# A change to a kernel

A Trainium2 kernel in raw Bass. Each change is traced through the code before it is run; then its result is given, and at the end why.

## The inputs

From the reference program:

~~~python
D_MODEL = 2048
BATCH = 1
SEQ = 256
DEPTH = 1
RET_HEADS = 4
RET_HEAD_DIM = 256
RET_WIDTH = RET_HEADS * RET_HEAD_DIM
RET_CHUNK = 128
RET_ROPE_THETA = 10000.0
MOBA_HEADS = 8
MOBA_HEAD_DIM = 128
MOBA_WIDTH = MOBA_HEADS * MOBA_HEAD_DIM
MOBA_BLOCK = 256
MOBA_TOPK = 3
MOBA_Q_CHUNK = 64
ROPE_THETA = 500000.0
ROT_DIM = MOBA_HEAD_DIM // 4
D_FF = 5632
CONV_WIDTH = 3
EPS = 1e-6
IN_SIZES = (RET_WIDTH, RET_WIDTH, RET_WIDTH, RET_WIDTH,
            MOBA_WIDTH, MOBA_WIDTH, MOBA_WIDTH,
            D_MODEL, D_MODEL)
IN_TOTAL = sum(IN_SIZES)
BRANCH_WIDTH = 1024
N_BRANCH = 3
A_HEADS = 8
A_KV_HEADS = 2
A_HEAD_DIM = 128
A_WIDTH = A_HEADS * A_HEAD_DIM
IDX_HEADS = 16
IDX_DIM = 64
TOPK_MAX = 256
IDX_SCALE = (IDX_DIM ** -0.5) * (IDX_HEADS ** -0.5)
A_SCALE = A_HEAD_DIM ** -0.5
B_HEADS = 8
B_Q_RANK = 512
B_KV_RANK = 256
B_NOPE = 128
B_ROPE = 64
B_QK_DIM = B_NOPE + B_ROPE
B_V = 128
B_WIDTH = B_HEADS * B_V
B_SCALE = B_QK_DIM ** -0.5
ROPE_THETA_2 = 10000.0
def setup_inputs(seed=0):
    out = dict(first_inputs(seed))
    for name, value in second_inputs(seed + 1).items():
        if name != "x":
            out[name + "_2"] = value
    return out
def setup_inputs(seed=0):
    import zlib
    import numpy as np
    out = dict(_drawn_inputs(seed))
    spreads = {}
    factors = {'ret_norm_w': 3.061,
     'conv_b': 6.304,
     'norm_g_2': 5.932,
     'mem_norm_g_2': 8.0,
     'a_q_norm_g_2': 8.0,
     'a_k_norm_g_2': 8.0,
     'b_q_lat_norm_g_2': 8.0,
     'b_kv_lat_norm_g_2': 8.0,
     'b_q_norm_g_2': 8.0,
     'b_k_norm_g_2': 8.0,
     'c_q_norm_g_2': 8.0,
     'c_k_norm_g_2': 8.0}
    for name, (base, spread) in spreads.items():
        noise = np.random.default_rng([zlib.crc32(name.encode()), seed]).standard_normal(out[name].shape)
        drawn = base * np.exp(spread * noise) if base else spread * noise
        out[name] = __import__('jax').numpy.asarray(drawn.astype(out[name].dtype))
    for name, factor in factors.items():
        out[name] = (out[name] * factor).astype(out[name].dtype)
    return out
~~~

## The kernel

This version passes the check below. Parts that the changes do not touch are left out, as marked.

~~~python
from contextlib import ExitStack
import concourse.bass as bass
import numpy as np
from concourse import mybir
F32 = mybir.dt.float32
F32R = mybir.dt.float32r
I32 = mybir.dt.int32
ALU = mybir.AluOpType
ACT = mybir.ActivationFunctionType
AX_X = mybir.AxisListType.X
ds = bass.ds
P = 128
D = 2048
S = 256
T = S // P
FF = 5632
CH = 512
GK = 2
# ... lines 19 to 24 left out
W = 1024
NCH = D // CH
GD = KT // GK
GW = W // P // GK
# ... lines 29 to 49 left out
MOBA0, RET0, C0, A0, B0, HEADS = 0, 8, 12, 16, 24, 28
PAR = {}
# ... lines 52 to 62 left out
def make_constants():
# ... lines 64 to 72 left out
    for h in range(4):
        lg = np.log1p(-np.exp2(-5.0 - h))
        own = np.where(tri, np.exp(lg * np.maximum(i[:, None] - i[None, :], 0)), 0)
        across = np.exp(lg * (i[:, None] + 1.0)) * np.exp(lg * (P - 1.0 - i[None, :]))
        decay[:, h] = np.concatenate([own.T, across.T, own.T], 1) / 16.0
# ... lines 78 to 101 left out
class At:
    def __init__(self, base, i=0, per=0):
        self.base, self.i, self.per = base, i, per
    def count(self, k=0):
        return self.base + k + self.i * self.per if self.per else self.base + k
    def slot(self, k):
        return (self.base + k) % RING
    def turn(self, k):
        n = (self.base + k) // RING
        return n + self.i * (self.per // RING) if self.per else n
class Chain:
    def __init__(self, wait, sem):
        self.wait, self.sem, self.total, self.k, self.i, self.per = wait, sem, 0, 0, 0, 0
    def link(self, ins):
        self.k += 1
        ins.then_inc(self.sem, 1)
# ... lines 118 to 123 stand in the diff
def build(nc, x_in, mem_in, w_stream, params, final_w, pos_pack, constants, out):
    with ExitStack() as ctx:
        def sem(name):
            return ctx.enter_context(nc.semaphore(name))
        START = DMA_SCRATCH + P
# ... lines 129 to 133 left out
        def sb(name, shape, dt, at):
            return nc.alloc_sbuf_tensor_at(name, shape, dt, offset=at)
        KB = 1024
        at_x, at_ht, at_pa, at_pb, at_u2 = take(16 * KB), take(32 * KB), take(36 * KB), take(16 * KB), take(16 * KB)
        at_u0, at_u1 = take(16 * KB), take(16 * KB)
        X = sb("X", [P, T, D], F32, at_x)
        HT = sb("HT", [P, KT, 2, S], F32R, at_ht)
# ... lines 141 to 144 left out
        MEMR = sb("MEMR", [P, T, D], F32, at_pa + 16 * KB)
# ... lines 146 to 148 left out
        MERGED = {"merged1": sb("MERGED1", [P, T, D], F32, at_pb), "merged2": sb("MERGED2", [P, T, D], F32, at_pa + 20 * KB)}
        at_sgx = take(16 * KB)
# ... lines 151 to 153 left out
        U = [sb("U0", [P, 8, 2, S], F32R, at_u0), sb("U1", [P, 8, 2, S], F32R, at_u1),
             sb("U2", [P, 8, 2, S], F32R, at_u2)]
        ACTT = sb("ACTT", [P, FT, 2, S], F32R, at_u0)
        FINALW = sb("FINALW", [P, D], F32, at_u0 + 8 * KB)
        FU = sb("FU", [P, FT, S + 2], F32, at_u1)
        FC = sb("FC", [P, FT, S], F32, at_u1 + 4160)
        FY = sb("FY", [P, 2, S], F32, at_u1 + 4160 + 4 * KB)
        FA = sb("FA", [P, FT, S], F32, at_pa + 16 * KB)
        FP = sb("FP", [P, FT, S], F32, at_pa + 20 * KB)
        DECAY = sb("DECAY", [P, 4, CAUS], F32, at_u2 + 8 * KB)
# ... lines 164 to 167 left out
        LATT = sb("LATT", [P, 6, 2, S], F32R, at_sgx + 4 * KB)
        SG = {"merge_moba": sb("SG_MOBA", [P, T, CH], F32, at_u2), "merge_c": sb("SG_C", [P, T, CH], F32, at_u2 + 12 * KB),
              "merge_a": sb("SG_A", [P, T, CH], F32, at_pa + 12 * KB)}
        TMP = sb("TMP", [P, T, CH], F32, at_pa + 16 * KB)
        SQQ = sb("SQQ", [P, T, 1536], F32, at_x)
        SQK = sb("SQK", [P, T, 8, P], F32, at_pa + 12 * KB)
        QK = sb("QK", [P, 2, T, 256], F32, at_x)
        QKT = sb("QKT", [P, 2, 2, S], F32, at_x + 4 * KB)
        SC = sb("SC", [P, 512], F32, at_x + 8 * KB)
        PR = sb("PR", [P, 512], F32, at_x + 10 * KB)
        PT = sb("PT", [P, 512], F32, at_x + 12 * KB)
        OF = sb("OF", [P, T, 256], F32, at_x + 14 * KB)
        VH = sb("VH", [P, 2, T, P], F32, at_u2 + 14 * KB)
        POSB = sb("POSB", [P, POSN], I32, at_u2 + 4 * KB)
        ANG = sb("ANG", [P, 2, T, 32], F32, at_u1)
        ANGI = sb("ANGI", [P, T * 32], I32, at_u1 + KB)
        BN = sb("BN", [P, 2, 2, T, P], F32, at_x)
# ... lines 185 to 190 stand in the diff
        BOF = sb("BOF", [P, 2, T, P], F32, at_sgx + 14 * KB)
        DI = sb("DI", [P, 8, P], I32, at_x)
        OH = sb("OH", [P, 2, 8, P], F32R, at_x + 4 * KB)
        BE = sb("BE", [64, 8, P], F32, at_x + 12 * KB)
        RAW = sb("RAW", [P, RING, GK, CH], F32, take(16 * KB))
        WH = sb("WH", [P, RING, GK, CH], F32R, take(16 * KB))
        WL = sb("WL", [P, RING, GK, CH], F32R, take(16 * KB))
# ... lines 198 to 205 left out
        MSC = sb("MSC", [P, T, NCH], F32, take(32))
        MST = sb("MST", [P, 2, T, 8], F32, take(128))
# ... lines 208 to 212 left out
        assert cursor[0] <= nc.sbuf_usable_end
# ... lines 214 to 219 left out
        def par(name, k=0, n=1):
            o = k + PAR[name][0]
            return PARAM[:, ds(o, n)]
        def gate_chunk(col):
            return SGX[:, ds(col * T, T * CH)].rearrange("p (t n) -> p t n", t=T)
        ident = con("ident")
# ... lines 226 to 266 left out
        qk_fixed = sem("qk_fixed")
        qk_tr = sem("qk_tr")
        qkt_ready = sem("qkt_ready")
# ... lines 270 to 282 left out
        head_out = sem("head_out")
# ... lines 284 to 323 left out
        block = ctx.enter_context(nc.Block())
        MOBA = dict(d=[128], causal=True, dv=128, scale=128 ** -0.5, u=1)
        RET = dict(d=[128, 128], causal=True, dv=256, scale=None, u=0)
# ... lines 327 to 361 left out
        def _(pool):
# ... lines 363 to 365 left out
            ch = Chain(hold, pool_chain)
# ... lines 367 to 404 left out
            with pool.Fori(0, 4) as h:
# ... lines 406 to 408 left out
                for a in range(2):
# ... lines 410 to 418 left out
                    if a:
                        ins.then_inc(qk_fixed, 1)
# ... lines 421 to 440 left out
            with pool.Fori(0, 4) as h:
# ... lines 442 to 447 left out
                pool.tensor_tensor(f, f, MS[:, 0:4].unsqueeze(2).broadcast_to([P, 4, 256]), ALU.mult).then_inc(qk_fixed, 1)
            ch.leave(4)
            hold(prod_free, 2 + PROD0["b_proj"])
            hold(head_out, C0 + 4 + 1)
            link(pool.tensor_copy(QK[:, 1, :, 0:64], PAC[:, 7, :, IK]))
            pool.tensor_copy(QK[:, 1, :, 64:P], PAC[:, 7, :, IK]).then_inc(idx_fixed, 1)
            with pool.Fori(0, 2) as i:
# ... lines 455 to 469 left out
            with pool.Fori(0, 2) as kv:
                for r in range(4):
                    hold(qk_tr, At(A0 + r, kv, 4).count(1))
# ... lines 473 to 476 left out
                    pool.tensor_tensor(QK[:, 0, :, 0:P], q, MST[:, 0, :, ds(kv * 4 + r, 1)].broadcast_to([P, T, P]),
                                       ALU.mult).then_inc(qk_fixed, 1)
# ... lines 479 to 484 left out
            with pool.Fori(0, 4) as i:
                ch.enter(i, 1 + 1 + 5)
                hold(qk_tr, At(B0, i, 1).count(1))
# ... lines 488 to 490 left out
                pool.tensor_tensor(BN[:, 0].rearrange("p r t d -> p t r d"), q[:, :, :, 0:P],
                                   q_rms.broadcast_to([P, T, 2, P]), ALU.mult)
                pool.tensor_tensor(BR[:, 0], q[:, :, :, P:192], q_rms.broadcast_to([P, T, 2, 64]), ALU.mult)
                pool.tensor_tensor(BN[:, 1].rearrange("p r t d -> p t r d"), k[:, :, :, 0:P],
                                   k_rms.broadcast_to([P, T, 2, P]), ALU.mult)
                link(pool.tensor_tensor(BR[:, 1], PB[:, :, PB_KPE].unsqueeze(2).broadcast_to([P, T, 2, 64]),
                                        k_rms.broadcast_to([P, T, 2, 64]), ALU.mult))
                f = BR[:].rearrange("p a t r d -> p a (t r) d")
                gains = par("brope", 0, 128).rearrange("p (a d) -> p a d", a=2).unsqueeze(2).broadcast_to([P, 2, T * 2, 64])
                link(pool.tensor_tensor(f, f, gains, ALU.mult))
                x = BR[:].rearrange("p a t r d -> p (a t) r d")
                cos, sin = [ROPE[:, n].rearrange("p a t d -> p (a t) d").unsqueeze(2).broadcast_to([P, 2 * T, 2, 32]) for n in range(2)]
                t1, t2 = [tile[:, 0:256].rearrange("p (n r d) -> p n r d", n=2 * T, r=2) for tile in (JK, BTMP)]
                rotate(x[:, :, :, 0:32], x[:, :, :, 32:64], cos, sin, t1, t2, qk_fixed)
            ch.leave(4)
        @block.tensor
        def _(pe):
            def group(g, j, body):
# ... lines 509 to 523 left out
            def product(g, n, j, nq, left, steps=None, before=None, cols=CH):
                pe.wait_ge(prod_free, n.count(1))
                for q in range(nq):
# ... lines 527 to 529 left out
                    if steps:
                        steps(j + q)
            def products(name, parts, i, steps=None, before=None):
                per = sum(nq for nq, _ in parts)
                j = 0
                for m, (nq, left) in enumerate(parts):
                    g, n = At(GROUP0[name], i, per), At(PROD0[name] + m, i, len(parts))
                    product(g, n, j, nq, left, (lambda p: steps(i, p)) if steps else None, before)
                    j += nq
            def product_loop(name, iters, parts, steps=None, first=0):
                with pe.Fori(first, iters) as i:
                    products(name, parts, i, steps)
            def straight(name, count, nq, left, steps=None, before=None):
                for m in range(count):
                    product(At(GROUP0[name]), At(PROD0[name] + m), m * nq, nq, left, steps, before)
            def transposes(name, src, ks):
                for k in ks:
# ... lines 547 to 549 left out
                    for t in range(T):
                        ins = pe.transpose(PS[:, 4 + at % 4, t * P:(t + 1) * P], src[:, t, k * P:(k + 1) * P], ident)
# ... lines 552 to 560 left out
            def head_transpose(br, H, parts):
                pe.wait_ge(qk_fixed, H.count(1))
                pe.wait_ge(head_out, H.count(1))
# ... lines 564 to 568 left out
                ins.then_inc(qk_tr, 1)
            def head_scores(br, H):
                pe.wait_ge(qkt_ready, H.count(1))
# ... lines 572 to 596 left out
            def moba_output(H, M, r):
                pe.wait_ge(v_copied, M.count(1))
                pe.wait_ge(head_out, H.count(1))
# ... lines 600 to 622 left out
            pe.sem_inc(qk_tr, 1)
# ... lines 624 to 658 left out
            def moba_step(i, p):
                for r in range(2):
                    H = At(MOBA0 + r, i, 2)
                    if p - 8 * r == 3:
                        pe.wait_ge(qk_tr, H.count(2))
                        pe.sem_inc(qkt_ready, 1)
# ... lines 665 to 687 left out
            pe.wait_ge(head_out, RET0 + 4 + 1)
            def up_steps(name, chunks_before):
                def steps(p):
                    if merged_tiles(p):
                        if name == "merged1":
                            pe.wait_ge(bias_copied, NBIAS + 1)
                        pe.wait_ge(merged_ready, chunks_before + p // GW)
                        transposes(name, MERGED[name], merged_tiles(p))
                return steps
            def out_steps(name, chunks_before):
                def steps(p):
# ... lines 699 to 706 left out
            steps, before = out_steps("merged1", 0)
# ... lines 708 to 790 left out
            def index_step(_, p):
                if p % 2 and p // 2 < PAIRS:
                    pe.wait_ge(idx_fixed, p // 2 + 2)
                    if p == 1:
                        for t in range(T):
                            pe.transpose(PS[:, 5, t * P:(t + 1) * P], QK[:, 1, t, 0:P], ident)
                    for t in range(T):
                        ins = pe.transpose(PS[:, 4, t * P:(t + 1) * P], QK[:, 0, t, 0:P], ident)
                    ins.then_inc(idx_tr, 1)
                elif p % 2 == 0 and 0 < p // 2 <= PAIRS:
# ... lines 801 to 808 left out
            products("b_proj", [(GD, HT)] * 3, 0, index_step)
# ... lines 810 to 819 left out
            products("gates_b0", [(GD, HT)], 0, latent_tiles)
            pe.wait_ge(tr_lo, TR["lat"] + 6)
            product_loop("merge_c", 2, [(GD, HT), (GW, U[0])] * 2, a_step)
# ... lines 823 to 827 left out
            def pair_transpose(H):
                pe.wait_ge(qk_fixed, H.count(1))
                pe.wait_ge(head_out, H.count(1))
                for a in range(2):
                    for r in range(2):
                        for t in range(T):
                            pe.transpose(PS[:, 4 + a, r * S + t * P:r * S + (t + 1) * P], BN[:, a, r, t, :], ident)
                for a in range(2):
                    for t in range(T):
                        ins = pe.transpose(PS[:, 6, a * S + t * P:a * S + (t + 1) * P],
                                           BR[:, a, t].rearrange("p r d -> p (r d)"), ident)
# ... lines 839 to 844 stand in the diff
                        pe.matmul(PS[:, 6 + r, cols[t]], BQT[:, r, t * P:(t + 1) * P], BQT[:, 2 + r, 0:(t + 1) * P],
                                  start=t == 0, stop=False, skip_group_check=True)
                for t in range(T):
                    for r in range(2):
                        d = slice(64 * r, 64 * r + 64)
                        ins = pe.matmul(PS[:, 6 + r, cols[t]], BQT[d, 4, t * P:(t + 1) * P], BQT[d, 5, 0:(t + 1) * P],
                                        start=False, stop=t == T - 1, skip_group_check=True)
                ins.then_inc(scores, 1)
            def pair_probs(H):
                pe.wait_ge(probs, H.count(1))
                for r in range(2):
                    for b in range(3):
                        ins = pe.transpose(PS[:, 4 + r, b * P:(b + 1) * P], BPR[:, r, b * P:(b + 1) * P], ident)
# ... lines 858 to 867 left out
            def pair_output(H):
                pe.wait_ge(o_rows, H.count(1))
                for r in range(2):
                    for t in range(T):
                        ins = pe.transpose(PS[:, 7, r * S + t * P:r * S + (t + 1) * P], BOF[:, r, t, :], ident)
# ... lines 873 to 890 stand in the diff
            steps, before = out_steps("merged2", NCH)
            straight("out2", NCH - 1, GD, HT, steps, before)
            g, n = At(GROUP0["out2"]), At(PROD0["out2"] + NCH - 1)
            pe.wait_ge(prod_free, n.count(1))
# ... lines 895 to 909 left out
        @block.scalar
        def _(act):
            ch = Chain(act.wait_ge, act_chain)
            link = ch.link
            def split(g, j):
                act.wait_ge(raw_landed[g.slot(j)], g.turn(j) * 16 + 16)
                if g.per or g.base + j >= RING:
                    act.wait_ge(group_used, g.count(j + 1 - RING))
                act.activation(WH[:, g.slot(j)], RAW[:, g.slot(j)], ACT.Copy).then_inc(hi_split, 1)
            def evacuate(n, end, dst):
                act.wait_ge(group_used, end)
                pair = 2 * (n.base % 2)
                act.activation(dst, PS[:, pair:pair + 2, :], ACT.Copy).then_inc(prod_free, 1)
            def evacuations(name, g, i, p, per_iter, dst, func=ACT.Copy, x_scale=False):
                if p % GD == GD - 1:
# ... lines 925 to 928 left out
                    o = dst(i * (per_iter * CH) + c * CH if n.per else c * CH)
# ... lines 930 to 933 left out
            def scaled_by_x(o, pair, func):
                for t in range(T):
                    ins = act.activation(o[:, t], PS[:, pair + t, :], func, scale=XR[:, t:t + 1])
# ... lines 937 to 954 left out
            def transposed(name, dst, ks, gain):
                for k in ks:
                    at = TR[name] + k
                    act.wait_ge(tr_done, at + 1)
                    act.activation(dst[:, k, 0, :], PS[:, 4 + at % 4, 0:S], ACT.Copy,
                                   scale=par(gain, k) if gain else 1.0).then_inc(tr_hi, 1)
            def head_transpose(br, H, gains, parts=2):
                act.wait_ge(qk_tr, H.count(2))
                for a in range(parts):
                    whole = len(set(br["d"])) == 1 and not gains
                    for c, n in enumerate([P] if whole else br["d"]):
                        w = S * len(br["d"]) if whole else S
                        dst = QKT[:, a].rearrange("p c s -> p (c s)")[0:n, c * S:c * S + w]
                        ins = act.activation(dst, PS[0:n, 4 + a, c * S:c * S + w], ACT.Copy,
                                             scale=par(gains[a], c) if gains and c < PAR[gains[a]][1] else 1.0)
                ins.then_inc(qkt_ready, 1)
# ... lines 971 to 976 left out
            def head_probs(br, H):
                act.wait_ge(pt_done, H.count(1))
                n = CAUS if br["causal"] else 512
                act.activation(PT[:, 0:n], PS[:, 7, 0:n], ACT.Copy).then_inc(pt_ready, 1)
            def head_output(br, H, h):
# ... lines 982 to 984 left out
                for c in range(nd):
                    dst = U[br["u"]][:, ds(h * nd + c, 1), 0, :]
                    ins = act.activation(dst, PS[:, bank:bank + 1, c * S:(c + 1) * S], ACT.Copy,
                                         scale=par("ret", h * nd + c) if br is RET else 1.0)
# ... lines 989 to 1008 left out
            act.activation(WH[:, 0, 0], RAW[:, 0, 0], ACT.Copy).then_inc(half_split, 1)
            act.activation(WH[:, 0, 1], RAW[:, 0, 1], ACT.Copy).then_inc(hi_split, 1)
# ... lines 1011 to 1017 left out
            for p in range(GD - 1, 2 * GD):
# ... lines 1019 to 1025 left out
                if p in (GD, GD + 1):
# ... lines 1027 to 1030 left out
                    ins = act.activation(JUNK[:, t, :], X[:, t, :], ACT.Square, scale=D ** -0.5, accum_out=XR[:, t:t + 1])
                    if t:
                        ins.then_inc(norm_ms, 1)
                if p in (GD + 3, 2 * GD - 1):
# ... lines 1035 to 1037 left out
                    scaled_by_x(MQKV[:, :, c * CH:(c + 1) * CH], 2 * c, ACT.Copy).then_inc(prod_free, 1)
            act.wait_ge(par_loaded, 16)
            act.activation(REL[:, 0, :], par("rel", 0, 32), ACT.Copy).then_inc(rel_hi, 1)
            act.wait_ge(ang_ready, 1)
            act.wait_ge(tables_loaded, 16)
            for a in range(2):
                act.activation(ROPE[:, 1, a], ANG[:, 0], ACT.Sin)
                ins = act.activation(ROPE[:, 0, a], ANG[:, 1], ACT.Sin, scale=-1.0, bias=con("hpi"))
            ins.then_inc(rope_ready, 1)
            project("moba_proj", 3, lambda c: MQKV[:, :, ds(c, CH)], first=1)
            def moba_step(i, p):
                for r in range(2):
                    st = head_steps(MOBA, At(MOBA0 + r, i, 2), At(r, i, 2), i * 2 + r, None, (None, 3, 6, 7))
                    if p - 8 * r in st:
                        st[p - 8 * r]()
# ... lines 1053 to 1062 stand in the diff
                        if steps:
                            steps(i, p)
                        b, r = p // (GD + GW), p % (GD + GW)
                        if r == GD - 1:
                            n = At(PROD0[name] + 2 * b, i, 2 * chunks)
                            act.wait_ge(group_used, g.count(p + 1))
                            act.wait_ge(prod_free, n.count(2))
                            pair = 2 * (n.base % 2)
                            if name == "merge_moba":
# ... lines 1072 to 1078 stand in the diff
                    head_transpose(RET, H, None)
                elif p == 7:
                    act.wait_ge(pv_done, H.count(1))
                    mean_squares([(PS[:, 4, t * 256:(t + 1) * 256], MS[:, t:t + 1]) for t in range(T)], 1 / 16.0, o_ms, JK[:])
                elif p == 10:
                    head_output(RET, H, i)
            act.wait_ge(head_out, RET0 + 1)
            act.dma_start(POSB[:], pos_pack[:, 0:POSN]).then_inc(pos_loaded, 16)
            merge("merge_moba", NCH, 1, 1, ret_step)
            def bias_step(i, p):
# ... lines 1089 to 1094 left out
                act.activation(BE[:].rearrange("p (b q) s -> p b (q s)", b=2), PS[0:64, 4:6, :], ACT.Copy).then_inc(bias_copied, 1)
                act.wait_ge(bias_copied, k.count(2))
                act.dma_start(bias_scratch[:, s % 3, ds(i * 16 + s // 3 * 8, 8), :], BE[:]).then_inc(bias_stored, 16)
            act.wait_ge(head_out, RET0 + 4 + 1)
            act.dma_start(MEMR[:], rows(mem_in)).then_inc(mem_loaded, 16)
            project("gates_ret", 2, gate_chunk, bias_step, func=ACT.Sigmoid)
            for p in range(NCH * GW):
# ... lines 1102 to 1104 left out
                if p % GW == 1:
                    cols = slice(p // GW * CH, (p // GW + 1) * CH)
                    act.dma_start(X[:, :, cols], rows(x_in)[:, :, cols]).then_inc(x_loaded, 16)
                transposed("merged1", HT, merged_tiles(p), None)
                if p == 3:
                    act.wait_ge(mem_loaded, 16)
                    for t in range(T):
                        ins = act.activation(JUNK[:, t, :], MEMR[:, t, :], ACT.Square, scale=D ** -0.5, accum_out=MS[:, t:t + 1])
                    ins.then_inc(norm_ms, 1)
            def chunk_squares(c):
# ... lines 1115 to 1117 left out
                for t in range(T):
                    ins = act.activation(JUNK[:, t, c * CH:(c + 1) * CH], X[:, t, c * CH:(c + 1) * CH], ACT.Square,
                                         scale=D ** -0.5, accum_out=MSC[:, t, c:c + 1])
                return ins
            for p in range(NCH * GD):
# ... lines 1123 to 1127 left out
                if 20 <= p < 28:
                    act.wait_ge(mem_turned, 16)
                    for k in (2 * p - 40, 2 * p - 39):
                        act.activation(MEMT[:, k, 0, :], MEMX[:, k], ACT.Copy,
                                       scale=par("mem", k)).then_inc(mem_hi, 1)
# ... lines 1133 to 1142 left out
            def up_copy(u, end, f, tile):
# ... lines 1144 to 1146 left out
                act.activation(FC[:, f, :], PS[:, 4 * (u.base % 2) + f, 0:S], ACT.Copy).then_inc(ffn_copied, 1)
# ... lines 1148 to 1150 left out
            def block_hi(blk, end):
# ... lines 1152 to 1154 left out
                act.activation(ACTT[:, :, 0, :], FP[:], ACT.Copy).then_inc(ffn_hi, 1)
# ... lines 1156 to 1186 left out
            for p in range(2 * GD):
# ... lines 1188 to 1192 left out
                if p in (4, 5):
                    act.wait_ge(x_done, p - 2)
                    ins = act.activation(PS[:, 4:8, :].rearrange("p b n -> p (b n)"), X[:, p - 4, :], ACT.Square,
                                         scale=D ** -0.5, accum_out=MST[:, 0, 0, p - 4:p - 3])
# ... lines 1197 to 1234 left out
            act.wait_ge(head_out, C0 + 4 + 1)
            squares = [(PAC[:, h // 4, t, h % 4 * P:(h % 4 + 1) * P], MST[:, 0, t, h:h + 1]) for h in range(8) for t in range(T)]
            squares += [(PAC[:, 2, t, h * P:(h + 1) * P], MST[:, 1, t, h:h + 1]) for h in range(2) for t in range(T)]
            def index_step(p):
                if p % 2 and p // 2 < PAIRS:
# ... lines 1240 to 1242 left out
                    act.activation(QKT[:, 0, 0, :], PS[:, 4, 0:S], ACT.Copy).then_inc(idx_ready, 1)
# ... lines 1244 to 1271 left out
            def gates_b(name, chunk, count, steps=None):
                for p in range(count * GD):
                    split(At(GROUP0[name]), p + RING)
                    evacuations(name, At(GROUP0[name]), 0, p, count, lambda c: gate_chunk(chunk * CH + c), ACT.Sigmoid)
                    if steps:
                        steps(p)
            def latent_steps(p):
                if p == 2:
                    act.activation(PB[:, :, PB_Z:PB_Z + W], PB[:, :, PB_Z:PB_Z + W], ACT.Silu).then_inc(gate_ready, 1)
                elif 3 <= p < 6:
# ... lines 1282 to 1288 left out
            merge("merge_c", 2, 2, 0, a_step)
            g0, n0 = GROUP0["b_up"], PROD0["b_up"]
            scale = 192 ** -0.5
            def square_q(c):
                act.wait_ge(prod_free, 2 + n0 + c + 1)
                cols = slice(c * CH, (c + 1) * CH)
                return act.activation(SQQ[:, :, cols], QB[:, :, cols], ACT.Square, scale=scale)
            def square_k(c):
                act.wait_ge(prod_free, 2 + n0 + 3 + c + 1)
                src = KVB[:, :, c * CH:(c + 1) * CH].rearrange("p t (h d) -> p t h d", h=2)[:, :, :, 0:P]
                return act.activation(SQK[:, :, 2 * c:2 * c + 2, :], src, ACT.Square, scale=scale)
            for p in range(10):
                split(At(g0), p + RING)
                if p == 0:
                    act.wait_ge(head_out, A0 + 8 + 1)
# ... lines 1304 to 1310 left out
                if p == 6:
                    square_q(2).then_inc(bq_sq, 1)
                if p > 6:
                    square_k(p - 7)
            square_k(3).then_inc(bk_sq, 1)
# ... lines 1316 to 1341 stand in the diff
            for p in range(NCH * GW):
                split(At(GROUP0["up_b"]), p + RING)
                transposed("merged2", HT, merged_tiles(p), None)
            for p in range(NCH * GD):
                if p + RING < NCH * GD:
                    split(At(GROUP0["out2"]), p + RING)
                if p in (1, 2):
                    transposed("merged2", HT, merged_tiles(NCH * GW + p), None)
# ... lines 1350 to 1358 left out
        @block.vector
        def _(dve):
            ch = Chain(dve.wait_ge, dve_chain)
            link = ch.link
# ... lines 1363 to 1366 left out
            def stream(name, iters, per, steps=None, first=0):
                with dve.Fori(first, iters) as i:
                    for p in range(per):
                        split(At(GROUP0[name], i, per), p + RING)
                        if steps:
                            steps(i, p)
# ... lines 1373 to 1403 left out
                    link(dve.scalar_tensor_tensor(out=SC[:, 0:CAUS], in0=PS[:, 6, 0:CAUS], scalar=br["scale"], in1=mask,
                                                  op0=ALU.mult, op1=ALU.add))
                    cut, end = P, CAUS
                else:
                    link(dve.tensor_scalar(SC[:], PS[:, 6, :], br["scale"], None, ALU.mult))
# ... lines 1409 to 1411 left out
            def head_values(br, H, gate):
                dv = br["dv"]
                if br is RET:
                    dve.wait_ge(o_rstd, At(H.base - RET0, H.i, H.per).count(1))
# ... lines 1416 to 1429 left out
            def moba_turn(H, a0):
                dve.wait_ge(qk_fixed, H.count(1))
# ... lines 1432 to 1436 left out
                if a0:
                    ins.then_inc(qk_tr, 1)
# ... lines 1439 to 1444 left out
            def head_output(br, H, h):
# ... lines 1446 to 1457 left out
                ins.then_inc(head_out, 1)
# ... lines 1459 to 1462 left out
            dve.memset(U[1][:, 0, :, :].bitcast(F32), 0.0).then_inc(warm_ready, 1)
# ... lines 1464 to 1469 left out
            for b in range(4):
                own = slice(32 * b, 32 * b + 32)
                dve.tensor_tensor(ident[own, own], col[own], row[own], ALU.is_equal).then_inc(ident_made, 1)
# ... lines 1473 to 1486 left out
            dve.tensor_tensor(REL[:, 1, :], par("rel", 0, 32), REL[:, 0, :].bitcast(F32), ALU.subtract).then_inc(rel_lo, 1)
# ... lines 1488 to 1503 left out
            stream("moba_proj", 3, 2 * GD, first=1)
            def moba_block(i, more):
                for p in range(2 * GD):
# ... lines 1507 to 1511 left out
                    elif s == 4:
                        moba_scale(H)
                    elif s == 7:
# ... lines 1515 to 1519 left out
            with dve.Fori(0, 3) as i:
                ch.enter(i, 4)
                moba_block(i, True)
            ch.leave(3)
# ... lines 1524 to 1534 stand in the diff
                        if steps:
                            steps(i, p)
                        b, r = p // (GD + GW), p % (GD + GW)
                        if r == GD + GW - 1:
                            n = At(PROD0[name] + 2 * b + 1, i, 2 * chunks)
                            dve.wait_ge(prod_free, n.count(2))
                            dve.wait_ge(group_used, g.count(p + 1))
                            ps = PS[:, 2 * (n.base % 2):2 * (n.base % 2) + 2, :]
                            m = merged[:, :, ds(i * (chunks * CH) + b * CH, CH)]
                            dve.tensor_tensor(TMP[:] if add else m, ps, SG[name][:], ALU.mult).then_inc(prod_free, 1)
# ... lines 1545 to 1550 stand in the diff
                if p in st:
                    st[p]()
            merge("merge_moba", NCH, 1, MERGED["merged1"], 0, ret_step)
            def bias_step(i, p):
                if p + 2 not in BIAS_AT:
# ... lines 1556 to 1565 left out
            with dve.Fori(0, 2) as i:
                ch.enter(i, len(BIAS_AT))
# ... lines 1568 to 1570 left out
            ch.leave(2)
            def up_chunk(name, merged, c):
                n, end = PROD0[name] + c, GROUP0[name] + (c + 1) * GW
# ... lines 1574 to 1579 left out
                dve.tensor_tensor(merged[:, :, cols], merged[:, :, cols], gated, ALU.add).then_inc(merged_ready, 1)
            dve.wait_ge(prod_free, 2 + PROD0["up_ret"])
            for p in range(NCH * GW):
                split(At(GROUP0["up_ret"]), p + RING)
                transposed("merged1", HT, merged_tiles(p), None)
                if p % GW == GW - 1:
                    up_chunk("up_ret", MERGED["merged1"], p // GW)
# ... lines 1587 to 1787 left out
            merge("merge_c", 2, 2, MERGED["merged2"], 4 * 2, a_step)
# ... lines 1789 to 1792 left out
                    dve.tensor_reduce(MST[:, 0].rearrange("p t h -> p (t h)"), SQQ[:].rearrange("p t (h d) -> p (t h) d", d=192),
                                      AX_X, ALU.add).then_inc(bq_ms, 1)
            dve.wait_ge(bk_sq, 1)
            dve.tensor_reduce(MST[:, 1].rearrange("p t h -> p (t h)"), SQK[:].rearrange("p t h d -> p (t h) d"),
                              AX_X, ALU.add).then_inc(bk_ms, 1)
# ... lines 1798 to 1812 stand in the diff
                    for r in range(2):
                        for t in range(T):
                            ins = dve.scalar_tensor_tensor(out=BOF[:, r, t], in0=PS[:, 6, r * S + t * P:r * S + (t + 1) * P],
# ... lines 1816 to 1827 stand in the diff
            for p in range(NCH * GW):
                split(At(GROUP0["up_b"]), p + RING)
                transposed("merged2", HT, merged_tiles(p), None)
                if p % GW == GW - 1:
                    up_chunk("up_b", MERGED["merged2"], p // GW)
            dve.wait_ge(x_back, 16)
            for p in range(NCH * GD):
                if p + RING < NCH * GD:
                    split(At(GROUP0["out2"]), p + RING)
                if p in (1, 2):
                    transposed("merged2", HT, merged_tiles(NCH * GW + p), None)
# ... lines 1839 to 1844 left out
                elif p % GD == GD - 1:
# ... lines 1846 to 1851 left out
def lay_out(x):
# ... lines 1853 to 1897 left out
    def par(name, value):
        o, n = PAR[name]
        pack[:, o:o + n] = value
# ... lines 1901 to 1944 left out
~~~

## The check

Each version is built for the chip and then run in the instruction-level simulator with its race detector on. The run must end, and the outputs must be finite and agree with the reference within bounds. A version can fail by a data race, a semaphore race, a deadlock, NaN or inf, wrong values, a read of memory that it has not written, or a refusal by the build. The simulator fills memory that was never written with NaN and refuses most reads of bytes that still belong to an earlier tile.

## Change 1, to the kernel above

~~~diff
--- before.py
+++ after.py
@@ -118,6 +118,9 @@
         self.wait(self.sem, self.total + self.k + self.i * self.per if self.per else self.total + self.k)
     def enter(self, i, per):
         self.total, self.k, self.i, self.per = self.total + self.k, 0, i, per
+    def again(self, i):
+        assert self.k == self.per, (self.k, self.per)
+        self.k, self.i = 0, i
     def leave(self, n):
         assert self.k == self.per, (self.k, self.per)
         self.total, self.k, self.i, self.per = self.total + n * self.per, 0, 0, 0
@@ -185,6 +188,7 @@
         BR = sb("BR", [P, 2, T, 2, 64], F32, at_x + 4 * KB)
         BQT = sb("BQT", [P, 6, S], F32, at_x + 6 * KB)
         BSC = sb("BSC", [P, 2, CAUS], F32, at_x + 12 * KB)
+        BQK = sb("BQK", [P, 12, P], F32, at_x)
         BTMP = sb("BTMP", [P, 256], F32, at_x + 15 * KB)
         BPR = sb("BPR", [P, 2, CAUS], F32, at_sgx + 8 * KB)
         BPT = sb("BPT", [P, 2, CAUS], F32, at_sgx + 11 * KB)
@@ -839,6 +843,7 @@
                 ins.then_inc(qk_tr, 1)
             def pair_scores(H):
                 pe.wait_ge(qkt_ready, H.count(1))
+                pe.wait_ge(head_out, H.count(1))
                 cols = (slice(0, P), slice(P, CAUS))
                 for r in range(2):
                     for t in range(T):
@@ -873,18 +878,19 @@
                 ins.then_inc(ot_done, 1)
             def b_step(i, p):
                 H = At(B0, i, 1)
-                if p == 1:
+                if p == 1 and isinstance(i, int):
                     pair_transpose(H)
-                elif p == 3:
+                elif p == 4:
                     pair_scores(H)
-                elif p == 6:
+                elif p == 7:
                     pair_probs(H)
-                elif p == 7:
+                elif p == 8:
                     pair_values(H, i)
-                elif p == 9:
+                elif p == 10:
                     pair_output(H)
             products("gates_b1", [(GD, HT)], 0)
-            product_loop("merge_a", NCH, [(GD, HT), (GW, U[1])], b_step)
+            products("merge_a", [(GD, HT), (GW, U[1])], 0, b_step)
+            product_loop("merge_a", NCH, [(GD, HT), (GW, U[1])], b_step, first=1)
             products("gates_b", [(GD, HT)] * 2, 0)
             pe.wait_ge(head_out, HEADS + 1)
             straight("up_b", NCH, GW, U[2], up_steps("merged2", NCH))
@@ -1053,10 +1059,9 @@
             project("ret_proj", 4, lambda c: PA[:, :, ds(c, CH)], moba_step)
             act.wait_ge(prod_free, 2 + PROD0["merge_moba"])
             act.activation(PA[:, :, 3 * W:4 * W], PA[:, :, 3 * W:4 * W], ACT.Silu).then_inc(gate_ready, 1)
-            def merge(name, iters, chunks, links=0, steps=None):
+            def merge(name, iters, chunks, links=0, steps=None, apart=0):
                 per = chunks * (GD + GW)
-                with act.Fori(0, iters) as i:
-                    ch.enter(i, links)
+                def block(i):
                     g = At(GROUP0[name], i, per)
                     for p in range(per):
                         split(g, p + RING)
@@ -1072,7 +1077,12 @@
                                 scaled_by_x(SG[name][:], pair, ACT.Sigmoid).then_inc(prod_free, 1)
                             else:
                                 act.activation(SG[name][:], PS[:, pair:pair + 2, :], ACT.Sigmoid).then_inc(prod_free, 1)
-                ch.leave(iters)
+                if apart:
+                    block(0)
+                with act.Fori(apart, iters) as i:
+                    ch.enter(i, links)
+                    block(i)
+                ch.leave(iters - apart)
             def ret_step(i, p):
                 H = At(RET0, i, 1)
                 if p == 4:
@@ -1316,26 +1326,30 @@
             gates_b("gates_b1", 1, 1)
             def b_step(i, p):
                 H = At(B0, i, 1)
-                if p == 1:
+                if p == 2 and not isinstance(i, int):
+                    act.wait_ge(qk_tr, H.count(2))
+                    act.activation(BQT[:, 0:2, :], BQT[:, 0:2, :], ACT.Copy, scale=par("bqn"))
+                    act.activation(BQT[:, 2:4, :], BQT[:, 2:4, :], ACT.Copy, scale=par("bkn")).then_inc(qkt_ready, 1)
+                elif p == 2:
                     act.wait_ge(qk_tr, H.count(2))
                     act.activation(BQT[:, 0:2, :], PS[:, 4, :].rearrange("p (r s) -> p r s", r=2), ACT.Copy, scale=par("bqn"))
                     act.activation(BQT[:, 2:4, :], PS[:, 5, :].rearrange("p (r s) -> p r s", r=2), ACT.Copy, scale=par("bkn"))
                     act.activation(BQT[:, 4:6, :], PS[:, 6, :].rearrange("p (a s) -> p a s", a=2), ACT.Copy).then_inc(qkt_ready, 1)
-                elif p == 4:
+                elif p == 5:
                     act.wait_ge(maxima, At(20, i, 1).count(1))
                     for t, cols in enumerate((slice(0, P), slice(P, CAUS))):
                         for r in range(2):
                             ins = act.activation(BPR[:, r, cols], BSC[:, r, cols], ACT.Exp, bias=BNM[:, t, r:r + 1],
                                                  accum_out=BRS[:, t, r:r + 1])
                     ins.then_inc(probs, 1)
-                elif p == 6:
+                elif p == 7:
                     act.wait_ge(pt_done, H.count(1))
                     act.activation(BPT[:], PS[:, 4:6, 0:CAUS], ACT.Copy).then_inc(pt_ready, 1)
-                elif p == 9:
+                elif p == 10:
                     act.wait_ge(ot_done, H.count(1))
                     act.activation(U[2][:, ds(i * 2, 2), 0, :], PS[:, 7, :].rearrange("p (r s) -> p r s", r=2),
                                    ACT.Copy).then_inc(ot_hi, 1)
-            merge("merge_a", NCH, 1, 0, b_step)
+            merge("merge_a", NCH, 1, 0, b_step, apart=1)
             act.wait_ge(head_out, HEADS + 1)
             act.dma_start(X[:], rows(x_scratch)).then_inc(x_back, 16)
             gates_b("gates_b", 2, 2)
@@ -1524,11 +1538,10 @@
             moba_block(3, False)
             dve.wait_ge(gate_ready, 1)
             dve.wait_ge(decay_loaded, 16)
-            def merge(name, iters, chunks, merged, links=0, steps=None):
+            def merge(name, iters, chunks, merged, links=0, steps=None, apart=False):
                 add = name == "merge_a"
                 per = chunks * (GD + GW)
-                with dve.Fori(0, iters) as i:
-                    ch.enter(i, links)
+                def block(i):
                     g = At(GROUP0[name], i, per)
                     for p in range(per):
                         split(g, p + RING)
@@ -1545,6 +1558,18 @@
                             if add:
                                 dve.wait_ge(prod_free, n.count(3))
                                 dve.tensor_tensor(m, m, TMP[:], ALU.add)
+                if apart:
+                    ch.enter(0, links)
+                    block(0)
+                    with dve.Fori(1, iters - 1) as i:
+                        ch.again(i)
+                        block(i)
+                    ch.again(iters - 1)
+                    block(iters - 1)
+                else:
+                    with dve.Fori(0, iters) as i:
+                        ch.enter(i, links)
+                        block(i)
                 ch.leave(iters)
             def ret_step(i, p):
                 st = head_steps(RET, At(RET0, i, 1), None, i, lambda t: PA[:, t, ds(i * 256 + 3 * W, 256)], (5, 8, 10))
@@ -1798,15 +1823,30 @@
             for p in range(GD):
                 split(At(GROUP0["gates_b1"]), p + RING)
             dve.wait_ge(gate_ready, 4)
+            def pair_turn(H, h):
+                if h == 0:
+                    dve.wait_ge(qk_fixed, H.count(1))
+                a = h // 2
+                for b in range(h % 2 * 2, h % 2 * 2 + 2):
+                    ins = dve.transpose(BQT[32 * b:32 * b + 32].rearrange("p n (t s) -> p (n t) s", t=T)[:, :, 32 * a:32 * a + 32],
+                                        BQK[32 * a:32 * a + 32, :, 32 * b:32 * b + 32])
+                if h == 7:
+                    ins.then_inc(qk_tr, 1)
             def b_step(i, p):
                 H = At(B0, i, 1)
-                if p == 3:
+                own, ahead = not (isinstance(i, int) and i == 0), not (isinstance(i, int) and i == NCH - 1)
+                if own and p < 2:
+                    pair_turn(H, 6 + p)
+                if ahead and 7 <= p < 11:
+                    for h in ((0, 1), (2,), (3, 4), (5,))[p - 7]:
+                        pair_turn(At(B0 + 1, i, 1), h)
+                if p == 4:
                     dve.wait_ge(scores, H.count(1))
                     link(dve.scalar_tensor_tensor(out=BSC[:], in0=PS[:, 6:8, 0:CAUS], scalar=192 ** -0.5,
                                                   in1=con("mask").unsqueeze(1).broadcast_to([P, 2, CAUS]), op0=ALU.mult, op1=ALU.add))
                     dve.tensor_reduce(BNM[:, 0], BSC[:, :, 0:P], AX_X, ALU.max, negate=True)
                     dve.tensor_reduce(BNM[:, 1], BSC[:, :, P:CAUS], AX_X, ALU.max, negate=True).then_inc(maxima, 1)
-                elif p == 7:
+                elif p == 8:
                     dve.wait_ge(probs, H.count(1))
                     link(dve.reciprocal(BRI[:], BRS[:]))
                     dve.wait_ge(pv_done, H.count(1))
@@ -1816,12 +1856,12 @@
                                                            scalar=BRI[:, t, r:r + 1], in1=PB[:, t, ds((i * 2 + r) * P + PB_Z, P)],
                                                            op0=ALU.mult, op1=ALU.mult)
                     ins.then_inc(o_rows, 1)
-                elif p == 9:
+                elif p == 10:
                     dve.wait_ge(ot_hi, H.count(1))
                     u = U[2][:, ds(i * 2, 2)]
                     dve.tensor_tensor(u[:, :, 1, :], PS[:, 7, :].rearrange("p (r s) -> p r s", r=2), u[:, :, 0, :].bitcast(F32),
                                       ALU.subtract).then_inc(head_out, 1)
-            merge("merge_a", NCH, 1, MERGED["merged2"], 2, b_step)
+            merge("merge_a", NCH, 1, MERGED["merged2"], 2, b_step, apart=True)
             for p in range(2 * GD):
                 split(At(GROUP0["gates_b"]), p + RING)
             dve.wait_ge(prod_free, 2 + PROD0["up_b"])
~~~

### Trace

1. The hunks, in order.
- `Chain.again` resets `k` and `i` and keeps `total`.
- New `BQK` is [P,12,P] fp32 at `at_x`, 6 KiB, over `BN` (0 to 4 KiB) and `BR` (4 to 6 KiB).
- PE `pair_scores` gains a `head_out` wait.
- PE `b_step` calls `pair_transpose` only for integer i, and the other steps move one later. Trip 0 is peeled and the loop runs 1..3.
- ACT `merge` gains `apart`, which peels block 0.
- ACT `b_step`, trips 1..3, scales `BQT[:,0:4]` in place after `qk_tr`. Its steps shift by one.
- DVE `merge` peels block 0 and the last block.
- DVE `pair_turn` does 32×32 transposes `BQK` → `BQT`, h=0..5 ahead at p=7..10 and h=6,7 at p=0,1 of the next trip, with a `qk_tr` increment at h=7.

2. Do the steps still fit in a trip? GW = 1024/128/2 = 4. With KT taken as 16 (its line is left out), GD = 8 and per = 12, so p=10 lies inside the trip. NCH = 4 equals HEADS − B0 = 4.

3. Does the layout match the old PE path? `BQK` slab n = 0..7 is `BN[a,r,t]`, with n = 4a+2r+t. The destination `"p n (t s) -> p (n t) s"` gives slab 2n'+t with n' = 2a+r, which is the same index.
Slabs 8..11 of `BQK` are `BR[a,t]`, 128 columns (r d), at index 8+2a+t. The destination n' = 4+a gives 8+2a+t as well.
Source partitions 32a.. with columns 32b.. go to destination partitions 32b.. with columns 32a... Over h = 0..7, a runs 0,0,1,1,2,2,3,3 and b runs {0,1},{2,3}, so all 16 blocks are covered. The Trainium skill ("VectorE: DVE Perf Modes") states that the DVE transposes 32×32 blocks into SBUF, and these operands are of that form. The instruction has one SBUF input, so the two-input quadrant hang is not in play.

4. `BQK` is a new name. No printed line writes `BQK`; the pool writes those bytes as `BN` and `BR`. How the simulator treats a read of these bytes under a second name is not decided by the printed lines, so this is a possible refusal only. If it applied, it would come at the first `pair_turn` in block 0, p=7.

5. `qk_tr` counts. Before B, the count is taken as B0+1 = 25, from `pe.sem_inc(qk_tr, 1)` plus 24 heads.
Trip 0: PE increments to 26, and ACT waits `count(2)` = 26.
Trips 1, 2, 3: DVE at p=1 (h=7) gives 27, 28, 29, and ACT waits 27, 28, 29.
The pool waits `At(B0,i,1).count(1)` = 25, 26, 27, 28 before it overwrites `BN`/`BR`. Pair 1 is written after PE's transposes of pair 0, and pair 2 after the last DVE transpose of pair 1. The increment to 27 follows the wait on `qk_fixed` 26, which follows the pool's wait for 26. Each value therefore has one source.

6. Can the new waits form a cycle? In block i at p=7, DVE waits `qk_fixed` ≥ 26+i, which is pair i+1. The pool needs `qk_tr` ≥ 26+i, given at p=1 of the same trip, so that wait is met.
PE `pair_scores` waits `head_out` ≥ 25+i, given by DVE at p=10 of trip i−1. PE's `qkt_ready` comes from ACT at p=2, after DVE p=1. All of these dependencies point backward.

7. Chain counts. DVE makes two links per block. After `enter(0,2)`, `again(i)` and `again(3)` each see k = 2, and `leave(4)` adds 8, as before. Inside `Fori(1,3)`, the wait values are total + k + 2i. ACT has links = 0, so k = per = 0 holds through `block(0)` and `leave(3)`.

8. Early `BQT` writes against PE's reads. The first write of pair i+1 is at p=7. At p=4 DVE ran `dve.wait_ge(scores, H.count(1))`, and `scores` rides on the last matmul reading `BQT`. Matmuls complete in program order, so this write-after-read is closed.

9. Early `BQT` writes against ACT's writes. ACT's p=2 writes precede `qkt_ready`, which precedes `scores` and then DVE p=4, so these are ordered too. ACT's in-place scale for pair i waits `qk_tr`, carried only by the last transpose (h=7, b=3). The 16 transposes write disjoint blocks on the in-order DVE queue, and the later increment covers the earlier writes. `BQT[:,4:6]` reaches PE through `qk_tr` and `qkt_ready`. The two ACT copies touch disjoint slices. The gains are per partition (d), as in the PSUM path.

10. Byte overlaps at `at_x`. `BQT` spans 6 to 12 KiB, `BSC` 12 to 15 KiB and `BTMP` 15 to 16 KiB. `BQK` ends where `BQT` starts, so input and output do not overlap. `BPR`, `BPT` and `BOF` lie in `at_sgx`.

11. What went with the removed `pair_transpose` in trips 1..3? Its waits were `qk_fixed`, now on DVE, and `head_out`, now in `pair_scores`.
Banks 6 and 7: the scores of trip i follow `head_out` of trip i−1, which is DVE's last read of bank 7. That follows the bank 6 reads at p=8 and ACT's `ot_hi`, so these banks are closed.
Banks 4 and 5: `pair_probs` waits `probs`. ACT increments it at p=5 of trip i, after its `BPT` copy at p=7 of trip i−1, so these are closed as well.

12. What did the pool's wait imply before? The old `qk_tr` increment came after PE's `head_out` wait, so the pool's write of pair i+1 followed `head_out` of pair i−1. Now DVE increments at p=1 of trip i, after its own `head_out` instruction of trip i−1, so the order survives. The scratch tiles `JK` and `BTMP` are not touched by the printed B steps of other engines.

13. Final `X` reload. ACT waits `head_out` ≥ 29, from DVE block 3 at p=10. The last `BQK` read is in block 3 at p=1, because `ahead` is false there, so the DMA over `at_x` follows it. PE's `BQT` reads are covered through `scores`.

14. DVE neighbours. At p=7..10 the transposes sit between the reductions, the reciprocal, the `BOF` writes and the `U[2]` subtraction, and none of these share bytes with `BQT` or `BQK`. Consecutive write sets of one `BQT` block (pairs i and i+1) are separated by the `qk_tr` → `qkt_ready` → `scores` waits. In block 3, i = 3 is an integer, so `own` is true and `ds(6,2)` is static. In the PE and ACT loops, i is a register for 1..3, so the integer branch runs once.

15. Weighing. Counts, layout and cross-engine orders all close on printed lines, and no fault is certain. Two possibilities remain: a build refusal of the cross-quadrant strided transpose, which would be met first, and a refused read under the name `BQK`. The riskiest new access is DVE's write of `BQT` at p=7 while trip i is still running, and `dve.wait_ge(scores, H.count(1))` at p=4 closes it. The forecast is a pass.

Verdict before the run: it passes the check (chance of passing: 66 in 100).

### Result

The version read memory that it had not written, or went out of bounds.

~~~text
RuntimeError: Attempt to read data for sbuf tensor BQK_100 (id: 57) accessed memory that's potentially conflicting with
  - BN_96 (line 138, 
~~~

## Trying a fix

Step 4 found this: the message, which is cut, refuses a read through `BQK_100` of bytes held by `BN_96`, as `pair_turn` makes. `BR` lies under slabs 8 to 11, so it needs the same cure: transposing from the names that the pool writes, without `BQK`.

~~~diff
--- before.py
+++ after.py
@@ -189,5 +189,4 @@
         BQT = sb("BQT", [P, 6, S], F32, at_x + 6 * KB)
         BSC = sb("BSC", [P, 2, CAUS], F32, at_x + 12 * KB)
-        BQK = sb("BQK", [P, 12, P], F32, at_x)
         BTMP = sb("BTMP", [P, 256], F32, at_x + 15 * KB)
         BPR = sb("BPR", [P, 2, CAUS], F32, at_sgx + 8 * KB)
@@ -1829,6 +1828,9 @@
                 a = h // 2
                 for b in range(h % 2 * 2, h % 2 * 2 + 2):
-                    ins = dve.transpose(BQT[32 * b:32 * b + 32].rearrange("p n (t s) -> p (n t) s", t=T)[:, :, 32 * a:32 * a + 32],
-                                        BQK[32 * a:32 * a + 32, :, 32 * b:32 * b + 32])
+                    src, dst = slice(32 * a, 32 * a + 32), slice(32 * b, 32 * b + 32)
+                    dve.transpose(BQT[dst, 0:4].rearrange("p n (t s) -> p (n t) s", t=T)[:, :, src],
+                                  BN[src].rearrange("p a r t d -> p (a r t) d")[:, :, dst])
+                    ins = dve.transpose(BQT[dst, 4:6].rearrange("p n (t s) -> p (n t) s", t=T)[:, :, src],
+                                        BR[src].rearrange("p a t r d -> p (a t) (r d)")[:, :, dst])
                 if h == 7:
                     ins.then_inc(qk_tr, 1)
~~~

Each block now takes 8 slabs from `BN` into `BQT[:, 0:4]` and 4 from `BR` into `BQT[:, 4:6]`, in the old slab order and under the names the pool wrote. The `qk_tr` increment still rides the last transpose on the in-order queue, and no count or space changes. The risks left are a refusal of the strided transpose across quadrants, or an ordering fault behind the first stop in block 0. The printed waits close those orders, so a pass is likelier. Chance of passing: 76 in 100.

The patched version passed the check.

The pass confirms that the split transposes build, and that reads under the names `BN` and `BR` satisfy the check; it was not run on a chip. The patch removes the read that the check refused, but it only quiets the check: it moves the same bytes into the same layout behind the same waits, now under the names that the pool wrote. It gives up the single transpose per block, so the forecast's "no count" holds for semaphores only: each pair now takes 32 DVE transposes, not 16. `BQK` had no other printed use.

## Why change 1 failed

The rule comes from the check: most reads are refused while the bytes belong to an earlier tile, whatever semaphore orders them. In the passing kernel the pool wrote `BN` and `BR` and PE read them under those names, so writer and reader matched. By the code, the failing and the patched version read the same bytes behind the same `qk_fixed` wait, so the name alone would not harm a chip (not run).

The trace in hindsight. Step 4 found the fault and released it: "How the simulator treats a read of these bytes under a second name is not decided by the printed lines, so this is a possible refusal only." The description of the check decides it. `BQK` occurs twice in the diff, in the `sb` call and as a transpose input, so it has no writer on any schedule.

Step 15 is therefore false in "no fault is certain", and the riskiest new access was this read, not the `BQT` write. Its other possibility, a build refusal of the transpose, did not occur: the failing version reached the simulator, and the patched version, which splits each transpose in two but keeps it across quadrants, passed. The layout in step 3 and the `qk_tr` values in step 5 hold on recount.

To carry over. When a change declares a new SBUF tensor over bytes that existing tensors occupy, find, before each read under the new name, a write under that name that covers the bytes read, with no write to them under another name in between. With none, the simulator refuses most such reads even though semaphores order them; slices or rearranged views of the tensor that was written do not have this problem.
